# A change to a kernel

A Trainium2 kernel in raw Bass. Each change is traced through the code before it is run; then its result is given, and at the end why.

## The inputs

From the reference program:

~~~python
D_MODEL = 1024
BATCH = 1
SEQ = 1024
DEPTH = 1
DSA_HEADS = D_MODEL // 128
DSA_HEAD_DIM = 64
DSA_LATENT = D_MODEL // 8
IDX_HEADS = 4
IDX_DIM = 32
TOPK_MAX = 256
DIFF_HEADS = D_MODEL // 256
DIFF_QK_DIM = 64
DIFF_V_DIM = 2 * DIFF_QK_DIM
DSA_OUT = DSA_HEADS * DSA_HEAD_DIM
DIFF_OUT = DIFF_HEADS * DIFF_V_DIM
MIX_WIDTH = DSA_OUT + DIFF_OUT
IN_SPLITS = (DSA_HEADS * DSA_HEAD_DIM,
             DSA_LATENT,
             IDX_HEADS * IDX_DIM,
             IDX_DIM,
             IDX_HEADS,
             DIFF_HEADS * 2 * DIFF_QK_DIM,
             DIFF_HEADS * 2 * DIFF_QK_DIM,
             DIFF_HEADS * DIFF_V_DIM)
IN_WIDTH = sum(IN_SPLITS)
Q_BLOCK = 128
N_GROUPS = 4
EXPERTS_PER_GROUP = 8
N_EXPERTS = N_GROUPS * EXPERTS_PER_GROUP
EXPERT_TOPK = 2
D_EXPERT = D_MODEL // 4
EPS = 1e-6
kernel_name = "hybrid_dsa_diffattn_hmoe_block"
_drawn_inputs = setup_inputs
def setup_inputs(seed: int = 0) -> dict:
    key = jax.random.key(seed)
    ks = jax.random.split(key, 26)
    f32 = jnp.float32
    D = D_MODEL
    def nrm(k, shape, std):
        return jax.random.normal(k, shape, f32) * std
    def gain(k, shape):
        return 1.0 + 0.05 * jax.random.normal(k, shape, f32)
    return {
        "x": nrm(ks[0], (BATCH, SEQ, D), 1.0),
        "c": nrm(ks[1], (BATCH, D), 1.0),
        "w_ada": nrm(ks[2], (DEPTH, D, 6 * D), 0.5 * D ** -0.5),
        "b_ada": nrm(ks[3], (DEPTH, 6 * D), 0.02),
        "g_attn": gain(ks[4], (DEPTH, D)),
        "w_in": nrm(ks[5], (DEPTH, D, IN_WIDTH), D ** -0.5),
        "g_kv": gain(ks[6], (DEPTH, DSA_LATENT)),
        "w_uk": nrm(ks[7], (DEPTH, DSA_HEADS, DSA_LATENT, DSA_HEAD_DIM), DSA_LATENT ** -0.5),
        "w_uv": nrm(ks[8], (DEPTH, DSA_HEADS, DSA_LATENT, DSA_HEAD_DIM), DSA_LATENT ** -0.5),
        "lam_q1": nrm(ks[9], (DEPTH, DIFF_QK_DIM), 0.1),
        "lam_k1": nrm(ks[10], (DEPTH, DIFF_QK_DIM), 0.1),
        "lam_q2": nrm(ks[11], (DEPTH, DIFF_QK_DIM), 0.1),
        "lam_k2": nrm(ks[12], (DEPTH, DIFF_QK_DIM), 0.1),
        "g_sub": gain(ks[13], (DEPTH, DIFF_V_DIM)),
        "w_out": nrm(ks[14], (DEPTH, MIX_WIDTH, D), MIX_WIDTH ** -0.5),
        "g_moe": gain(ks[15], (DEPTH, D)),
        "w_group": nrm(ks[16], (DEPTH, D, N_GROUPS), D ** -0.5),
        "b_group": nrm(ks[17], (DEPTH, N_GROUPS), 0.01),
        "w_router": nrm(ks[18], (DEPTH, D, N_EXPERTS), D ** -0.5),
        "b_router": nrm(ks[19], (DEPTH, N_EXPERTS), 0.01),
        "w_gate": nrm(ks[20], (DEPTH, N_EXPERTS, D, D_EXPERT), D ** -0.5),
        "w_up": nrm(ks[21], (DEPTH, N_EXPERTS, D, D_EXPERT), D ** -0.5),
        "w_down": nrm(ks[22], (DEPTH, N_EXPERTS, D_EXPERT, D), D_EXPERT ** -0.5),
        "g_final": gain(ks[23], (D,)),
    }
def setup_inputs(seed=0):
    import zlib
    import numpy as np
    out = dict(_drawn_inputs(seed))
    spreads = {}
    factors = {'g_kv': 7.386,
     'lam_q1': 8.0,
     'lam_k1': 8.0,
     'lam_k2': 43.744,
     'g_sub': 5.134,
     'g_moe': 3.457,
     'b_group': 8.0,
     'b_router': 8.0,
     'lam_q2': 8.0}
    for name, (base, spread) in spreads.items():
        noise = np.random.default_rng([zlib.crc32(name.encode()), seed]).standard_normal(out[name].shape)
        drawn = base * np.exp(spread * noise) if base else spread * noise
        out[name] = __import__('jax').numpy.asarray(drawn.astype(out[name].dtype))
    for name, factor in factors.items():
        out[name] = (out[name] * factor).astype(out[name].dtype)
    return out
~~~

## The kernel

This version passes the check below. Parts that the changes do not touch are left out, as marked.

~~~python
import math
from contextlib import ExitStack
import concourse.bass as bass
from concourse import mybir
F32 = mybir.dt.float32
I32 = mybir.dt.int32
U32 = mybir.dt.uint32
ALU = mybir.AluOpType
ACT = mybir.ActivationFunctionType
AX_X = mybir.AxisListType.X
P = 128
BANK = 512
def tile_at(i):
    return ("diff", "dsa")[i // 32], i // 8 % 4, 7 - i % 8
def groups_of(i):
# ... lines 16 to 21 stand in the diff
                 g_sub, w_out, g_moe, w_group, b_group, w_router, b_router, w_gate, w_up, w_down, g_final, out):
    _, S, D = x.shape
    T = S // P
    KC = D // P
    _, NH, LAT, DH = w_uk.shape
    DV = g_sub.shape[1]
    QD = lam_q1.shape[1]
# ... lines 29 to 33 left out
    IH = 4
    ID = 32
    OFF_LAT = NH * DH
    OFF_FQ = OFF_LAT + LAT + IH * ID + ID + IH
    NIDX = OFF_FQ - OFF_LAT
    DIFF = (w_in.shape[2] - OFF_FQ) // 3
    NDIFF = DIFF // DV
    TOPK = min(256, S // 4)
# ... lines 42 to 46 left out
    FIXED = 4
    WIDE = 10
    PAIRS = (NE - FIXED - WIDE) // 2
    EXTRA = 3
    RING = 5
    NOV = 21
    BODY = FIXED + WIDE + PAIRS
    NSTEP = BODY + EXTRA
# ... lines 55 to 66 stand in the diff
    while len(order) < BODY:
        order += [a for a in (next(wide, None), next(paired, None)) if a is not None]
    order += list(range(BODY, NSTEP))
    first_w, at = [], 0
    for tile in order:
        first_w.append(at)
        at += 2 if FIXED + WIDE <= tile < BODY else 1
    first_w.append(at)
    assert NSTEP % 2 == 0 and (NOV - EXTRA) % 2 == 0
    assert NH == 2 * UNITS and NDIFF == UNITS and DE == 256 and NE == 32 and NG == 4 and T0 == 2
    sel_tiles = list(range(T0, T))
    sc_off, at = {}, 0
    for t in sel_tiles:
        sc_off[t] = at
# ... lines 81 to 86 stand in the diff
    ctx = ExitStack()
    with ctx:
        def sb(name, shape, dt=F32):
            return ctx.enter_context(nc.sbuf_tensor(name, shape, dt))
        def sem(name):
            return ctx.enter_context(nc.semaphore(name))
        class Chain:
            def __init__(self, eng, s):
                self.eng, self.s, self.base, self.n = eng, s, 0, 0
            def __call__(self, ins):
                ins.then_inc(self.s, 1)
                self.n += 1
                self.eng.wait_ge(self.s, self.base + self.n)
            def loop(self, u, per):
                self.start = self.n if isinstance(self.base, int) and self.base == 0 else self.start
                self.base, self.n, self.per = self.start + u * per, 0, per
            def leave(self, times, late=0):
                assert self.n == self.per - late, (self.n, self.per, late)
                self.n, self.base = self.start + times * self.per - late, 0
        HT = sb("HT", [P, KC, S])
        QKV = sb("QKV", [P, 6 * 4096])
        X = sb("X", [P, 8192])
        SC = sb("SC", [P, SCW])
        BIAS = sb("BIAS", [P, 3, S])
        R = sb("R", [P, S])
        ident = sb("ident", [P, P])
        ones = sb("ones", [P, P])
        before = sb("before", [P, P])
# ... lines 115 to 124 left out
        gkv = sb("gkv", [P, LAT])
        gsub = sb("gsub", [P, DV])
        lam2 = sb("lam2", [P, 4])
        wuk = sb("wuk", [P, NH, DH])
        wuv = sb("wuv", [P, NH, DH])
        wgr = sb("wgr", [P, KC, NR])
# ... lines 131 to 136 stand in the diff
        rin = sb("rin", [P, 4, 2])
        osb = sb("osb", [P, 2, P])
        osq = sb("osq", [P, P])
# ... lines 140 to 146 left out
        eid = sb("eid", [P, NE], I32)
        tie = sb("tie", [P, NE])
        ovi = sb("ovi", [P, NOV + 2], I32)
        PS = ctx.enter_context(nc.psum_tensor("PS", [P, 8, BANK], F32))
        vrows = BIAS[0:MODC + 2 * KC, 0, 0:P]
        lamv = BIAS[:, 1, 0:4 * QD].rearrange("p (a n) -> p a n", a=4)
# ... lines 153 to 168 stand in the diff
        vf = QKV[:, 5 * 4096:6 * 4096]
        HF = HT[:, :, :].rearrange("p k n -> p (k n)")
        sc_buf = [X[:, 2 * S * n:2 * S * (n + 1)].rearrange("p (m n) -> p m n", m=2) for n in range(3)]
        PT = X[:, 6 * S:8 * S].rearrange("p (g n) -> p g n", g=4)
        wo = QKV[:, 3 * 4096:5 * 4096].rearrange("p (k n) -> p k n", k=KC)
        mod_rows = QKV[:, 5 * 4096:6 * 4096]
# ... lines 175 to 190 left out
        sel_tmp = [[BIAS[:, i, :] for i in range(3)], [X[:, S * i:S * (i + 1)] for i in (2, 3, 4)]]
        def dist(t):
            return R[:, S - P * (t + 1):S]
        consts, pchain = sem("consts"), sem("pchain")
        small_in = sem("small_in")
        x_in = [sem(f"x_in{i}") for i in range(T // 2)]
        ada_in = [sem(f"ada_in{i}") for i in range(4)]
        vec_in, acc_cols, ada_done, acc_rows, acc_pool, arow_ps, arow_sb = (
# ... lines 199 to 205 stand in the diff
        cols_ps, cols_sb, cexp_done, cact_done = sem("cols_ps"), sem("cols_sb"), sem("cexp_done"), sem("cact_done")
        sq_done, rstd_done, xn_done = sem("sq_done"), sem("rstd_done"), sem("xn_done")
        xt_ps, xt_act, xt_dve, aff_done = sem("xt_ps"), sem("xt_act"), sem("xt_dve"), sem("aff_done")
        wcopy = sem("wcopy")
        iqk_ps, iqk_sb, lat_ps, lat_sb, lat_sq, lat_rstd, ckv_done = (
            sem(n) for n in ("iqk_ps", "iqk_sb", "lat_ps", "lat_sb", "lat_sq", "lat_rstd", "ckv_done"))
        ckvT_ps, ckvT_sb = sem("ckvT_ps"), sem("ckvT_sb")
        ix_ps, ix_relu, ix_acc, ix_mask = sem("ix_ps"), sem("ix_relu"), sem("ix_acc"), sem("ix_mask")
        kv_ps, kv_sb, pj_ps, pj_sb = sem("kv_ps"), sem("kv_sb"), sem("pj_ps"), sem("pj_sb")
        dchain, sel_done = sem("dchain"), sem("sel_done")
        qk_done, bias_diff, bias_dsa, max_done, exp_done, probs_done = (
            sem(n) for n in ("qk_done", "bias_diff", "bias_dsa", "max_done", "exp_done", "probs_done"))
        tr_done, pt_act, pt_dve, pv_done = (sem(n) for n in ("tr_done", "pt_act", "pt_dve", "pv_done"))
        o_square, o_rstd, o_done, ot_done, ot_copied, half_copied = (
            sem(n) for n in ("o_square", "o_rstd", "o_done", "ot_done", "ot_copied", "half_copied"))
        wo_in, gf_in = sem("wo_in"), sem("gf_in")
        op_ps, x2_done, x2_sq, x2_rstd, h2_done = (
            sem(n) for n in ("op_ps", "x2_done", "x2_sq", "x2_rstd", "h2_done"))
        h2_out = [sem(f"h2_out{i}") for i in range(2)]
        h2T_ps, h2T_sb, lg_ps, lg_sb = (sem(n) for n in ("h2T_ps", "h2T_sb", "lg_ps", "lg_sb"))
        gexp_done, gmax_done, e2_in, e2_done, sel_ps, sel_in = (
            sem(n) for n in ("gexp_done", "gmax_done", "e2_in", "e2_done", "sel_ps", "sel_in"))
        oh_done, lst_ps, route_done = sem("oh_done"), sem("lst_ps"), sem("route_done")
        gu_in = [sem(f"gu_in{i}") for i in range(RING)]
        dn_in = [sem(f"dn_in{i}") for i in range(RING)]
        xg_in = [sem(f"xg_in{i}") for i in range(2)]
        y_out = [sem(f"y_out{i}") for i in range(2)]
        idx_done, t_ps, t_sb, gu_ps, sg_done, hid_done, ht_ps, ht_sb, dn_ps, y_sb, rows_out = (
            sem(n) for n in ("idx_done", "t_ps", "t_sb", "gu_ps", "sg_done", "hid_done", "ht_ps",
                             "ht_sb", "dn_ps", "y_sb", "rows_out"))
        yg_in = [sem(f"yg_in{i}") for i in range(4)]
        cb_done, fin_sq, fin_rstd, fin_done, fin_out = (
            sem(n) for n in ("cb_done", "fin_sq", "fin_rstd", "fin_done", "fin_out"))
# ... lines 239 to 247 left out
        hh_done, x2_half = sem("hh_done"), sem("x2_half")
# ... lines 249 to 267 left out
        def gate_up_load(sp, e, b):
            for dst, src in ((gu_at[b][:, 0:2048], wg_d), (gu_at[b][:, 2048:4096], wu_d)):
                sp.dma_start(dst, src[bass.ds(e, 1)].rearrange("o p n -> (o p) n")).then_inc(gu_in[b], 16)
# ... lines 271 to 277 stand in the diff
        @block.sync
        def _(sp):
            sp.dma_start(vrows[0:MODC, :], b_ada[0, 0:2 * D].rearrange("(j p) -> j p", p=P)).then_inc(vec_in, 16)
            for i, v in enumerate((c, g_attn)):
# ... lines 282 to 290 left out
            def b_load(r):
                sp.dma_start(brow[:, r % 2, :], b_ada[:, BANK * (4 + r):BANK * (5 + r)]).then_inc(b_in[r % 2], 16)
            for i in range(4):
                ada_load(i)
            for r in range(2):
                b_load(r)
            for i in range(4):
# ... lines 298 to 309 stand in the diff
                    ada_load(8 + r)
# ... lines 311 to 326 stand in the diff
                sp.wait_ge(row_out[i], 8 * NROW)
            sp.wait_ge(pv_done, GROUPS[NA // 2])
            sp.dma_start(mod_rows[:, 0:D], mod_dram[:, 0:D].partition_broadcast(P).rearrange("p o n -> p (o n)")
                         ).then_inc(vec_in, 16)
            sp.wait_ge(pv_done, GROUPS[NA])
            for t in range(T):
                sp.dma_start(XT[:, t, :], x_d[t]).then_inc(x_in[min(t, 1)], 16)
                if t == 0:
                    sp.dma_start(mod_rows[:, D:4 * D], mod_dram[:, D:4 * D].partition_broadcast(P).rearrange(
# ... lines 336 to 349 left out
            def store(n, row, b):
                sp.wait_ge(y_sb, n + 1)
                sp.dma_start(y_dram[bass.ds(row, P), :], ysb[b]).then_inc(y_out[b], 16)
            def expert_of(w):
                step = max(n for n in range(NSTEP) if first_w[n] <= w)
                tile, half = order[step], w - first_w[step]
# ... lines 356 to 388 left out
            with sp.Fori(0, (NOV - EXTRA) // 2) as i:
                for b in range(2):
                    with sp.If(n_ov > 2 * i + (b + EXTRA)):
# ... lines 392 to 395 left out
                        sp.wait_ge(y_out[b], i * 16 + 16 * (NSTEP // 2 + 1))
                        settle(sp)
            for b in range(2):
                sp.wait_ge(y_out[b], 16 * (NSTEP // 2))
# ... lines 400 to 405 left out
        def _(pool):
            link = Chain(pool, pchain)
            pool.memset(ident[:, :], 0.0).then_inc(pchain, 1)
# ... lines 409 to 413 left out
            pool.memset(ones[:, :], 1.0).then_inc(consts, 1)
# ... lines 415 to 425 left out
            pool.affine_select(out=R[:, :], in_=R[:, :], compare_op=ALU.is_ge, fill=NEG, base=S - P,
                               pattern=[[-1, S]], channel_multiplier=1).then_inc(consts, 1)
# ... lines 428 to 431 left out
            rstd(0, T, D).then_inc(rstd_done, 1)
            pool.wait_ge(wi_in, 16)
            for k in range(4):
                pool.tensor_copy(WIK[:, :, ID * k:ID * (k + 1)], WI[:, :, LAT + IH * ID:LAT + IH * ID + ID]
# ... lines 436 to 444 stand in the diff
                for j in range(KC):
                    pool.tensor_scalar(w[:, j, :], w[:, j, :], cact[:, j:j + 1], 0.0, ALU.mult, ALU.add
                                       ).then_inc(pchain, 1)
                link.n += KC
                pool.wait_ge(pchain, link.n)
                for n in (4, 2):
                    link(pool.tensor_tensor(w[:, 0:n, :], w[:, 0:n, :], w[:, n:2 * n, :], ALU.add))
                pool.tensor_tensor(w[:, 0, :], w[:, 0, :], w[:, 1, :], ALU.add).then_inc(acc_pool, 1)
            for r in (4, 5):
                chunk_sums(r)
# ... lines 455 to 468 stand in the diff
            def dsa_bias(j):
                i, m = NA // 2 + j // 2, j % 2
                _, u, t = tile_at(i)
                w = P * (t + 1)
                src = SC[:, sc_off[t]:sc_off[t] + w] if t >= T0 else dist(t)
                pool.wait_ge(max_done, NA + j - 2 if j >= 2 else 2 * T * (UNITS - 1))
# ... lines 475 to 482 left out
            for i, t in enumerate(sel_tiles):
                w = P * (t + 1)
                sc = SC[:, sc_off[t]:sc_off[t] + w]
                above, _, run = (a[:, 0:w] for a in sel_tmp[i % 2])
                pool.wait_ge(sel_kept, i + 1)
# ... lines 488 to 490 left out
            pool.wait_ge(sel_done, NS)
# ... lines 492 to 554 left out
            for t in range(T):
                pool.wait_ge(fin_sq, t + 1)
                rstd(3 * T + t, 1, D).then_inc(fin_rstd, 1)
# ... lines 558 to 560 left out
        def _(act):
# ... lines 562 to 571 left out
            act.activation(cexp[:, :], cols[:, MODC:MODC + KC], ACT.Exp, scale=-1.0).then_inc(cexp_done, 1)
            for t in range(T):
# ... lines 574 to 576 left out
                act.activation(BIAS[:, 2, :], XT[:, t, :], ACT.Square, accum_out=ss[:, t:t + 1]).then_inc(sq_done, 1)
            act.dma_start(wuk[:, :, :], w_uk[0].rearrange("h c d -> c h d")).then_inc(small_in, 16)
            act.dma_start(wuv[:, :, :], w_uv[0].rearrange("h c d -> c h d")).then_inc(small_in, 16)
# ... lines 580 to 582 left out
            for g in range(0, 2 * KC, 2):
                act.wait_ge(xt_ps, g + 1)
                act.activation(HT[:, g // 2, 0:BANK], PS[:, g % 4, :], ACT.Identity, bias=mod[:, g // 2:g // 2 + 1],
# ... lines 586 to 601 stand in the diff
                    act.wait_ge(lat_sq, t)
                act.activation(BIAS[:, 2, 0:LAT], X[:, 2 * S + LAT * t:2 * S + LAT * (t + 1)], ACT.Square,
                               accum_out=ss[:, T + t:T + t + 1]).then_inc(lat_sq, 1)
            for n in range(IH * NS):
                t = sel_tiles[n // IH]
                act.wait_ge(ix_ps, n + 1)
# ... lines 608 to 636 stand in the diff
                act.activation(sc, sc, ACT.Exp, bias=nmx[:, i % 4, m:m + 1], scale=-1.0,
                               accum_out=rs[:, i % 4, m:m + 1]).then_inc(exp_done, 1)
            def keep_turned(i, j):
# ... lines 640 to 644 left out
                act.activation(PT[:, g % 4, 0:w], PS[:, 4 + g % 2, 0:w], ACT.Copy).then_inc(pt_act, 1)
# ... lines 646 to 653 left out
            def copy_out(i):
                _, u, t = tile_at(i)
                act.wait_ge(ot_done, i + 1)
                act.activation(HT[:, UNITS + u, P * t:P * (t + 1)], PS[:, 6 + i % 2, 256:384], ACT.Copy
                               ).then_inc(ot_copied, 1)
            def copy_half(h):
                act.wait_ge(pv_done, GROUPS[NA // 2 + 4 * h + 4])
                act.activation(HT[:, h // 2, BANK * (1 - h % 2):BANK * (2 - h % 2)], PS[:, 6 + h % 2, :], ACT.Copy
                               ).then_inc(half_copied, 1)
# ... lines 663 to 669 stand in the diff
                    if not on_dve(GROUPS[i] + j):
                        keep_turned(i, j)
                if 2 <= i < NA // 2 + 2:
                    copy_out(i - 2)
                elif i > NA // 2 and i % 4 == 0:
# ... lines 675 to 745 left out
        def _(dve):
# ... lines 747 to 757 left out
            def ada_sums(b, count):
                w = ada[b]
# ... lines 760 to 762 left out
                                                  in1=w[:, 0, :], op0=ALU.mult, op1=ALU.add))
                dve.sem_inc(count, 1)
# ... lines 765 to 773 stand in the diff
                dve.wait_ge(ada_in[i], 16)
                ada_sums(i, acc_cols)
# ... lines 776 to 780 left out
            for g in range(1, 2 * KC, 2):
                dve.wait_ge(xt_ps, g + 1)
# ... lines 783 to 797 left out
            for t in range(T):
                dve.wait_ge(lat_ps, t + 1)
                dve.tensor_copy(ckv[:, LAT * t:LAT * (t + 1)], PS[:, 4 + t % 2, 0:LAT]).then_inc(lat_sb, 1)
                dve.tensor_scalar(iw[:, t, :], PS[:, 4 + t % 2, LAT:LAT + IH], IH ** -0.5, None, ALU.mult
                                  ).then_inc(lat_sb, 1)
            dve.wait_ge(lat_sb, 2 * T)
            for n in range(IH * NS):
                t, h = sel_tiles[n // IH], n % IH
                w = P * (t + 1)
                dst = SC[:, sc_off[t]:sc_off[t] + w]
                dve.wait_ge(ix_relu, n + 1)
                if h == 0:
                    dve.tensor_scalar(dst, RL[:, n % 2, 0:w], iw[:, t, h:h + 1], None, ALU.mult).then_inc(ix_acc, 1)
                else:
# ... lines 812 to 819 stand in the diff
                                         scalar=ss[:, T + t:T + t + 1], in1=gkv[:, :], op0=ALU.mult, op1=ALU.mult
                                         ).then_inc(ckv_done, 1)
# ... lines 822 to 855 stand in the diff
                sc = SC[:, sc_off[t]:sc_off[t] + w]
                above, on, run = (a[:, 0:w] for a in sel_tmp[i % 2])
                th = thr.bitcast(F32)[:, i:i + 1]
                if i >= 2:
                    dve.wait_ge(sel_done, i - 1)
                dve.tensor_scalar(above, sc, th, 0.0, ALU.is_gt, ALU.add, accum_out=cnt[:, 1, i:i + 1]
                                  ).then_inc(dchain, 1)
                link.n += 1
                link(dve.tensor_scalar(on, sc, th, None, ALU.is_equal))
                dve.tensor_scalar(cnt[:, 1, i:i + 1], cnt[:, 1, i:i + 1], -1.0, float(TOPK), ALU.mult, ALU.add
                                  ).then_inc(dchain, 1)
                link.n += 1
                link(dve.tensor_tensor_scan(run, dist(t), on, 0.0, ALU.max, ALU.add))
                dve.scalar_tensor_tensor(out=run, in0=run, scalar=cnt[:, 1, i:i + 1], in1=on, op0=ALU.is_le,
                                         op1=ALU.mult).then_inc(sel_kept, 1)
            def score(i, m):
# ... lines 872 to 879 left out
                c0 = S - w if i < NA // 2 else 0
# ... lines 881 to 884 left out
            def normalize(i):
# ... lines 886 to 893 left out
                dve.tensor_scalar(rin[:, r, 1:2], rin[:, r, 1:2], lam2[:, 0:1], None, ALU.mult).then_inc(dchain, 1)
# ... lines 895 to 905 left out
            def sub_norm(i):
# ... lines 907 to 910 left out
                dve.scalar_tensor_tensor(out=osb[:, b, :], in0=PS[:, 6 + b, 0:DV], scalar=oss[:, 2 + b:3 + b],
                                         in1=gsub[:, :], op0=ALU.mult, op1=ALU.mult).then_inc(o_done, 1)
            dve.wait_ge(sel_done, NS)
            for i in range(2):
# ... lines 915 to 921 stand in the diff
                    if on_dve(GROUPS[i] + j):
                        keep_turned(i, j)
# ... lines 924 to 937 left out
            for t in range(T + 2):
# ... lines 939 to 950 left out
                if t < T:
                    for h in range(2):
                        n = 2 * t + h
                        part = slice(BANK * h, BANK * (h + 1))
# ... lines 955 to 978 left out
            em, tmp, carry, ri, past = rbig[0], rbig[1], rbig[5], rbig[6], rbig[7]
# ... lines 980 to 1009 left out
            n_ov, ov_end, ov_base, key_e, place, cap, base, jump = (ovc[:, i, :] for i in range(8))
# ... lines 1011 to 1146 left out
        def _(pe):
# ... lines 1148 to 1150 left out
            pe.transpose(PS[:, 6, 0:nv], vrows, ident[0:nv, 0:nv]).then_inc(cols_ps, 1)
            pe.wait_ge(xn_done, T)
            for g in range(2 * KC):
                j, half = g // 2, g % 2
                if g >= 4:
                    pe.wait_ge(xt_act if half == 0 else xt_dve, (g - 4) // 2 + 1)
# ... lines 1157 to 1159 left out
                end.then_inc(xt_ps, 1)
# ... lines 1161 to 1170 left out
            for n in range(4):
                for j in range(KC):
                    end = pe.matmul(PS[:, n, :], WI[:, j, LAT:LAT + P] if n < 2 else WIK[:, j, :],
                                     HT[:, j, BANK * (n % 2):BANK * (n % 2 + 1)], start=(j == 0), stop=(j == KC - 1))
                end.then_inc(iqk_ps, 1)
            def ada_row(r):
                if r >= 4:
                    pe.wait_ge(acc_pool, r - 3)
                else:
# ... lines 1180 to 1187 stand in the diff
            for r in range(4):
                ada_row(r)
            for t in range(T):
                if t >= 2:
                    pe.wait_ge(lat_sb, 2 * (t - 1))
                for j in range(KC):
# ... lines 1194 to 1228 stand in the diff
                                     start=(j == 0), stop=(j == KC - 1))
                end.then_inc(pj_ps, 1)
            def project_rows(b, half):
                for i in range(4):
                    t = 4 * half + i
                    for j in range(KC):
# ... lines 1235 to 1254 stand in the diff
                kind, u, t = tile_at(i)
                w, n = P * (t + 1), score_bank(i)
                if i >= 1:
                    pe.wait_ge(max_done, score_banks_free(i))
                for c0 in range(0, w, BANK):
                    c1 = min(c0 + BANK, w)
# ... lines 1261 to 1272 left out
            def turn(i, j):
# ... lines 1274 to 1277 left out
                for m in range(1 if i < NA // 2 else 2):
                    for b in range(b0, b1):
                        c0 = P * (b - b0 + m * (b1 - b0))
# ... lines 1281 to 1283 left out
            def pv(i, j):
# ... lines 1285 to 1295 left out
                for b in range(b0, b1):
# ... lines 1297 to 1300 left out
                    for m in range(2):
                        c0, v0 = P * (b - b0 + m * (b1 - b0)), DH * (2 * u + m)
# ... lines 1303 to 1449 left out
~~~

## The check

Each version is built for the chip and then run in the instruction-level simulator with its race detector on. The run must end, and the outputs must be finite and agree with the reference within bounds. A version can fail by a data race, a semaphore race, a deadlock, NaN or inf, wrong values, a read of memory that it has not written, or a refusal by the build. The simulator fills memory that was never written with NaN and refuses most reads of bytes that still belong to an earlier tile.

## Change 1, to the kernel above

~~~diff
--- before.py
+++ after.py
@@ -16,6 +16,8 @@
     kind, _, t = tile_at(i)
     step = 4 if kind == "diff" else 2
     return [(b, min(b + step, t + 1)) for b in range(0, t + 1, step)]
+def behind(p):
+    return 3 + 9 * p // 5
 def on_dve(g):
     return g % 3 == 2
 def hybrid_layer(nc, x, c, w_ada, b_ada, g_attn, w_in, g_kv, w_uk, w_uv, lam_q1, lam_k1, lam_q2, lam_k2,
@@ -55,12 +57,14 @@
     NT = BODY + NOV
     MODC = 2 * KC
     NROW = 6 * D // BANK - 4
+    HALVES = 2 * (3 * DIFF + NH * DH) // P
+    KV = NH + T
     UNITS = 4
     NA = 2 * UNITS * T
     GROUPS = [0]
     for i in range(NA):
         GROUPS.append(GROUPS[-1] + len(groups_of(i)))
-    assert D == 1024 and S == 1024 and DH == 64 and QD == 64 and DV == 128 and LAT == 128
+    assert HALVES == 32 and KV == 16 and D == 1024 and S == 1024 and DH == 64 and QD == 64 and DV == 128 and LAT == 128
     wide = iter(range(FIXED, FIXED + WIDE))
     paired = iter(range(FIXED + WIDE, BODY))
     order = list(range(FIXED))
@@ -81,6 +85,8 @@
         at += P * (t + 1)
     SCW = at
     NS = len(sel_tiles)
+    ONACT = 2
+    ONDVE = NS - ONACT
     h2_dram = nc.dram_tensor("h2_rows", [S, D], F32, kind="Internal").ap()
     mod_dram = nc.dram_tensor("modulation_row", [1, NROW * BANK], F32, kind="Internal").ap()
     y_dram = nc.dram_tensor("expert_rows", [NT * P, D], F32, kind="Internal").ap()
@@ -131,6 +137,8 @@
         bgr = sb("bgr", [P, NR])
         iw = sb("iw", [P, T, IH])
         tk = sb("tk", [P, 6, NS], U32)
+        lim = sb("lim", [P, NS])
+        up = sb("up", [P, 8, ONACT], U32)
         cnt = sb("cnt", [P, 2, NS])
         nmx = sb("nmx", [P, 4, 2])
         rs = sb("rs", [P, 4, 2])
@@ -153,16 +161,15 @@
         ada = [QKV[:, 4096 * i:4096 * (i + 1)].rearrange("p (j n) -> p j n", j=KC) for i in range(4)]
         WI = QKV[:, 4 * 4096:4 * 4096 + KC * NIDX].rearrange("p (j n) -> p j n", j=KC)
         brow = QKV[0:1, 18720:18720 + 2 * BANK].rearrange("p (a n) -> p a n", a=2)
-        mrow = QKV[0:1, 22560:22560 + 2 * BANK].rearrange("p (a n) -> p a n", a=2)
+        mrow = [QKV[0:1, a:a + BANK] for a in (22560, 23072, 23584, 19744)]
         WIK = QKV[:, 5 * 4096:5 * 4096 + KC * P].rearrange("p (j n) -> p j n", j=KC)
         WD = QKV[:, 5 * 4096 + 1024:5 * 4096 + 1024 + KC * (LAT + IH)].rearrange("p (j n) -> p j n", j=KC)
         XT = X[:, :].rearrange("p (t d) -> p t d", t=T)
-        iqT = [X[:, S * i:S * (i + 1)] for i in (0, 5, 6, 7)]
+        iqT = X[:, 0:S]
         ikT = X[:, S:2 * S]
         ckvT, ckv = X[:, 0:S], X[:, 2 * S:3 * S]
         RL = X[:, 3 * S:5 * S].rearrange("p (a n) -> p a n", a=2)
         WS = X[:, 5 * S:7 * S].rearrange("p (a j n) -> p a j n", a=2, j=KC)
-        zero_rows = X[:, 7 * S:8 * S]
         k_at = {"dsa": 0, "diff": 4 * 4096}
         q_at = {"dsa": 2 * 4096, "diff": 3 * 4096}
         vd = QKV[:, 4096:2 * 4096].rearrange("p (t n) -> p t n", t=T)
@@ -199,7 +206,7 @@
             sem(n) for n in ("vec_in", "acc_cols", "ada_done", "acc_rows", "acc_pool", "arow_ps", "arow_sb"))
         b_in, row_out = [sem(f"b_in{i}") for i in range(2)], [sem(f"row_out{i}") for i in range(2)]
         oht_done, place_done = sem("oht_done"), sem("place_done")
-        iq_zero, sel_kept = sem("iq_zero"), sem("sel_kept")
+        sel_kept, trial_set, act_counted = sem("sel_kept"), sem("trial_set"), sem("act_counted")
         mod_rows_in, gmoe_in, rows_done = sem("mod_rows_in"), sem("gmoe_in"), sem("rows_done")
         wi_in, ws_in = sem("wi_in"), [sem(f"ws_in{i}") for i in range(2)]
         lam_ready, lam_exp, op_sb = sem("lam_ready"), sem("lam_exp"), sem("op_sb")
@@ -271,7 +278,7 @@
         def down_load(sp, e, b):
             sp.dma_start(dn_at[b], wd_d[bass.ds(e, 1)].rearrange("o p n -> (o p) n")).then_inc(dn_in[b], 16)
         eid_done = sem("eid_done")
-        passed, zero_done, fill_out = sem("passed"), sem("zero_done"), sem("fill_out")
+        passed = sem("passed")
         def settle(eng):
             eng.sem_inc(passed, 1)
         block = ctx.enter_context(nc.Block())
@@ -298,12 +305,12 @@
                 sp.wait_ge(ada_done, i + 1)
                 ada_load(4 + i)
             for r in range(NROW):
-                if r == 6:
-                    sp.wait_ge(ix_ps, IH * NS)
+                if r == 4:
+                    sp.wait_ge(xt_ps, 2 * KC)
                     for i in range(2):
                         sp.dma_start(WS[:, i], win_d[:, :, P * i:P * (i + 1)]).then_inc(ws_in[i], 16)
                 sp.wait_ge(arow_sb, r + 1)
-                sp.dma_start(mod_dram[:, BANK * r:BANK * (r + 1)], mrow[:, r % 2, :]).then_inc(row_out[r % 2], 16)
+                sp.dma_start(mod_dram[:, BANK * r:BANK * (r + 1)], mrow[r % 4]).then_inc(row_out[r % 2], 16)
                 if r + 2 < NROW:
                     b_load(r + 2)
                 if r + 4 < NROW:
@@ -311,16 +318,11 @@
             for i in range(2, 4):
                 sp.wait_ge(pj_ps, 2 * (i - 1))
                 sp.dma_start(WS[:, i % 2], win_d[:, :, P * i:P * (i + 1)]).then_inc(ws_in[i % 2], 16)
-            sp.wait_ge(zero_done, 1)
-            for j in range(NOV - 12):
-                sp.dma_start(y_dram[(BODY + j) * P:(BODY + j + 1) * P, :], zero_rows).then_inc(fill_out, 16)
             with sp.Fori(2, 8) as a:
                 for b in range(2):
                     sp.wait_ge(pj_ps, 4 * a + 2 * b - 2)
                     sp.dma_start(WS[:, b], win_d[:, :, bass.ds(a * (2 * P) + (OFF_FQ + P * (b - 4)), P)]
                                  ).then_inc(ws_in[b], 16)
-                    sp.dma_start(y_dram[bass.ds(a * (2 * P) + (BODY + NOV - 16 + b) * P, P), :], zero_rows
-                                 ).then_inc(fill_out, 16)
             sp.wait_ge(qk_done, NA)
             sp.dma_start(wo, w_out[0].rearrange("(k p) n -> p k n", p=P)).then_inc(wo_in, 16)
             for i in range(2):
@@ -436,9 +438,6 @@
                                  ).then_inc(wcopy, 1)
             pool.tensor_copy(WD[:, :, 0:LAT], WI[:, :, 0:LAT]).then_inc(wcopy, 1)
             pool.tensor_copy(WD[:, :, LAT:LAT + IH], WI[:, :, NIDX - IH:NIDX]).then_inc(wcopy, 1)
-            pool.wait_ge(xt_ps, 2 * KC)
-            for iq in iqT:
-                pool.memset(iq, 0.0).then_inc(iq_zero, 1)
             def chunk_sums(r):
                 w = ada[r % 4]
                 pool.wait_ge(ada_in[r % 4], 16 * (r // 4 + 2))
@@ -455,14 +454,12 @@
             pool.wait_ge(lat_sq, T)
             rstd(T, T, LAT).then_inc(lat_rstd, 1)
             chunk_sums(6)
+            chunk_sums(7)
             for i, t in enumerate(sel_tiles):
                 pool.wait_ge(ix_acc, IH * (i + 1))
                 diag = SC[:, sc_off[t] + P * t:sc_off[t] + P * (t + 1)]
                 pool.affine_select(out=diag, in_=diag, compare_op=ALU.is_ge, fill=LOW, base=0,
                                    pattern=[[-1, P]], channel_multiplier=1).then_inc(ix_mask, 1)
-            chunk_sums(7)
-            pool.wait_ge(ix_ps, IH * NS)
-            pool.memset(zero_rows, 0.0).then_inc(zero_done, 1)
             def diff_bias(u):
                 pool.tensor_scalar(BIAS[:, u % 2, :], R[:, :], 2.0 ** (-8 * (u + 1) / NDIFF), 0.0, ALU.mult, ALU.add
                                    ).then_inc(bias_diff, 1)
@@ -586,16 +583,10 @@
                                scale=sc1[:, g // 2:g // 2 + 1]).then_inc(xt_act, 1)
             act.wait_ge(lam_ready, 2)
             act.activation(lam2[:, 2:4], lam2[:, 0:2], ACT.Exp).then_inc(lam_exp, 1)
-            act.wait_ge(iq_zero, IH)
             for n in range(4):
                 act.wait_ge(iqk_ps, n + 1)
-                part = slice(BANK * (n % 2), BANK * (n % 2 + 1))
-                if n < 2:
-                    for h in range(IH):
-                        rows_h = slice(ID * h, ID * (h + 1))
-                        act.activation(iqT[h][rows_h, part], PS[rows_h, n, :], ACT.Copy).then_inc(iqk_sb, 1)
-                else:
-                    act.activation(ikT[:, part], PS[:, n, :], ACT.Copy).then_inc(iqk_sb, 1)
+                act.activation((iqT if n < 2 else ikT)[:, BANK * (n % 2):BANK * (n % 2 + 1)], PS[:, n, :], ACT.Copy
+                               ).then_inc(iqk_sb, 1)
             for t in range(T):
                 act.wait_ge(lat_sb, 2 * t + 2)
                 if t:
@@ -608,29 +599,52 @@
                 if n >= 2:
                     act.wait_ge(ix_acc, n - 1)
                 act.activation(RL[:, n % 2, 0:P * (t + 1)],
-                               PS[:, 2 * (n % 2):2 * (n % 2) + 2, :].rearrange("p a n -> p (a n)")[:, 0:P * (t + 1)],
+                               PS[:, 2 * (n % IH):2 * (n % IH) + 2, :].rearrange("p a n -> p (a n)")[:, 0:P * (t + 1)],
                                ACT.Relu, scale=ID ** -0.5).then_inc(ix_relu, 1)
-            for n in range(2):
-                act.wait_ge(ckvT_ps, n + 1)
-                act.activation(ckvT[:, BANK * n:BANK * (n + 1)], PS[:, 4 + n, :], ACT.Copy).then_inc(ckvT_sb, 1)
-            for n in range(2 * UNITS):
+            for r in range(4, NROW):
+                act.wait_ge(arow_ps, r + 1)
+                act.wait_ge(row_out[r % 2], 16 * (r // 2 - 1))
+                act.activation(mrow[r % 4], PS[0:1, 6 + r % 2, :], ACT.Copy).then_inc(arow_sb, 1)
+            def keep_projected(p):
+                if p == HALVES // 2:
+                    for i in range(2):
+                        act.wait_ge(row_out[i], 8 * NROW)
+                at = 2 * 4096 + BANK * p
+                act.wait_ge(pj_ps, p + 1)
+                act.activation(QKV[:, at:at + BANK], PS[:, p % 4, :], ACT.Copy, scale=DH ** -0.5 if p < HALVES // 2 else 1.0
+                               ).then_inc(pj_sb, 1)
+            def keep_kv(n):
+                dst = QKV[:, k_at["dsa"] + BANK * n:k_at["dsa"] + BANK * (n + 1)] if n < 2 * UNITS else vd[:, n - 2 * UNITS, :]
                 act.wait_ge(kv_ps, n + 1)
-                act.activation(QKV[:, k_at["dsa"] + BANK * n:k_at["dsa"] + BANK * (n + 1)], PS[:, 4 + n % 2, :], ACT.Copy).then_inc(kv_sb, 1)
-            for t in range(T):
-                act.wait_ge(kv_ps, 2 * UNITS + t + 1)
-                act.activation(vd[:, t, :], PS[:, 4 + t % 2, :], ACT.Copy).then_inc(kv_sb, 1)
-            for r in (6, 7):
-                act.wait_ge(arow_ps, r + 1)
-                act.wait_ge(row_out[r % 2], 16 * (r // 2))
-                act.activation(mrow[:, r % 2, :], PS[0:1, 6 + r % 2, :], ACT.Copy).then_inc(arow_sb, 1)
-            for i in range(2):
-                act.wait_ge(row_out[i], 8 * NROW)
-            for a0, a1, scale in ((0, 4, DH ** -0.5), (4, 8, 1.0)):
-                with act.Fori(a0, a1) as a:
-                    for n in range(4):
-                        act.wait_ge(pj_ps, 4 * a + n + 1)
-                        act.activation(QKV[:, bass.ds(a * (4 * BANK) + (2 * 4096 + BANK * n), BANK)], PS[:, n, :],
-                                       ACT.Copy, scale=scale).then_inc(pj_sb, 1)
+                act.activation(dst, PS[:, 4 + n % 2, :], ACT.Copy).then_inc(kv_sb, 1)
+            act.wait_ge(ix_acc, IH * NS)
+            act.wait_ge(ix_mask, NS)
+            for step in range(32):
+                act.wait_ge(trial_set, step + 1)
+                for k in range(ONACT):
+                    i, n = ONDVE + k, ONACT * step + k
+                    t = sel_tiles[i]
+                    w = P * (t + 1)
+                    if n >= 2:
+                        act.wait_ge(act_counted, n - 1)
+                    act.activation(RL[:, n % 2, 0:w], SC[:, sc_off[t]:sc_off[t] + w], ACT.Sign,
+                                   bias=tk[:, 4, i:i + 1].bitcast(F32), scale=-1.0, accum_out=cnt[:, 0, i:i + 1]
+                                   ).then_inc(act_counted, 1)
+                if step == 1:
+                    for n in range(2):
+                        act.wait_ge(ckvT_ps, n + 1)
+                        act.activation(ckvT[:, BANK * n:BANK * (n + 1)], PS[:, 4 + n, :], ACT.Copy
+                                       ).then_inc(ckvT_sb, 1)
+                for p in range(HALVES):
+                    if behind(p) == step:
+                        keep_projected(p)
+                        if 2 <= p < KV + 2:
+                            keep_kv(p - 2)
+            for p in range(HALVES):
+                if behind(p) >= 32:
+                    keep_projected(p)
+                    if 2 <= p < KV + 2:
+                        keep_kv(p - 2)
             def exp(i, m):
                 sc = sc_buf[i % 3][:, m, 0:P * (tile_at(i)[2] + 1)]
                 act.wait_ge(max_done, 2 * i + m + 1)
@@ -663,7 +677,6 @@
             for i in range(2):
                 for m in range(2):
                     exp(i, m)
-            act.wait_ge(fill_out, 16 * NOV)
             for i in range(NA):
                 n = len(groups_of(i))
                 for j in range(min(n, 2)):
@@ -765,9 +778,7 @@
             def keep_row(r):
                 dve.wait_ge(arow_ps, r + 1)
                 dve.wait_ge(b_in[r % 2], 16 * (r // 2 + 1))
-                if r >= 2:
-                    dve.wait_ge(row_out[r % 2], 16 * (r // 2))
-                dve.tensor_tensor(mrow[:, r % 2, :], PS[0:1, 6 + r % 2, :], brow[:, r % 2, :], ALU.add
+                dve.tensor_tensor(mrow[r % 4], PS[0:1, 6 + r % 2, :], brow[:, r % 2, :], ALU.add
                                   ).then_inc(arow_sb, 1)
             dve.wait_ge(cact_done, 1)
             for i in range(4):
@@ -812,8 +823,6 @@
                     dve.wait_ge(ix_acc, n)
                     dve.scalar_tensor_tensor(out=dst, in0=RL[:, n % 2, 0:w], scalar=iw[:, t, h:h + 1], in1=dst,
                                              op0=ALU.mult, op1=ALU.add).then_inc(ix_acc, 1)
-                if n in (19, 23):
-                    keep_row(4 if n == 19 else 5)
             dve.wait_ge(lat_rstd, 1)
             for t in range(T):
                 dve.scalar_tensor_tensor(out=ckv[:, LAT * t:LAT * (t + 1)], in0=ckv[:, LAT * t:LAT * (t + 1)],
@@ -822,34 +831,60 @@
             u_, bit, trial, mask, thr, keep = (tk[:, i, :] for i in range(6))
             link(dve.memset(u_.bitcast(F32), 0.0))
             link(dve.memset(bit.bitcast(F32), -0.0))
+            for i, t in enumerate(sel_tiles):
+                w = P * (t + 1)
+                dve.memset(lim[:, i:i + 1], float(w - TOPK if i < ONDVE else w - 2 * TOPK + 1)).then_inc(dchain, 1)
+            link.n += NS
             dve.wait_ge(ix_mask, NS)
-            def threshold(src, beside=None):
-                if beside is not None:
-                    beside.then_inc(dchain, 1)
-                    link.n += 1
+            def threshold(src, done, value):
                 link(dve.tensor_scalar(mask.bitcast(I32), src.bitcast(I32), 31, -1, ALU.arith_shift_right,
                                        ALU.bitwise_xor))
-                link(dve.scalar_tensor_tensor(out=thr.bitcast(I32), in0=mask.bitcast(I32), scalar=-2147483648,
-                                              in1=src.bitcast(I32), op0=ALU.bitwise_or, op1=ALU.bitwise_xor))
-            with dve.Fori(0, 8) as it:
-                link.loop(it, 4 * (6 + NS))
-                for _ in range(4):
-                    link(dve.tensor_tensor(trial, u_, bit, ALU.bitwise_or))
-                    threshold(trial, dve.tensor_scalar(bit, bit, 1, None, ALU.logical_shift_right))
-                    for i, t in enumerate(sel_tiles):
-                        w = P * (t + 1)
-                        if i >= 3:
-                            dve.wait_ge(dchain, link.base + (link.n + i - 2))
-                        dve.tensor_scalar(BIAS[:, i % 3, 0:w], SC[:, sc_off[t]:sc_off[t] + w],
-                                          thr.bitcast(F32)[:, i:i + 1], 0.0, ALU.is_ge, ALU.add,
-                                          accum_out=cnt[:, 0, i:i + 1]).then_inc(dchain, 1)
-                    link.n += NS
-                    dve.wait_ge(dchain, link.base + link.n)
-                    link(dve.tensor_scalar(keep, cnt[:, 0, :], float(TOPK), None, ALU.is_ge))
-                    settle(dve)
-                    link(dve.copy_predicated(u_, keep, trial))
-            link.leave(8)
-            threshold(u_)
+                dve.scalar_tensor_tensor(out=thr.bitcast(I32), in0=mask.bitcast(I32), scalar=-2147483648,
+                                         in1=src.bitcast(I32), op0=ALU.bitwise_or, op1=ALU.bitwise_xor
+                                         ).then_inc(done, 1)
+                dve.wait_ge(done, value)
+            for step in range(32):
+                link(dve.tensor_tensor(trial, u_, bit, ALU.bitwise_or))
+                threshold(trial, trial_set, step + 1)
+                for i, t in enumerate(sel_tiles[:ONDVE]):
+                    w = P * (t + 1)
+                    if i >= 3:
+                        dve.wait_ge(dchain, link.n + i - 2)
+                    dve.tensor_scalar(BIAS[:, i % 3, 0:w], SC[:, sc_off[t]:sc_off[t] + w],
+                                      thr.bitcast(F32)[:, i:i + 1], 0.0, ALU.is_lt, ALU.add,
+                                      accum_out=cnt[:, 0, i:i + 1]).then_inc(dchain, 1)
+                link.n += ONDVE
+                dve.tensor_scalar(bit, bit, 1, None, ALU.logical_shift_right).then_inc(dchain, 1)
+                link.n += 1
+                dve.wait_ge(dchain, link.n)
+                dve.wait_ge(act_counted, ONACT * (step + 1))
+                link(dve.tensor_tensor(keep, cnt[:, 0, :], lim[:, :], ALU.is_le))
+                link(dve.copy_predicated(u_, keep, trial))
+            threshold(u_, trial_set, 33)
+            for k in range(ONACT):
+                i, t = ONDVE + k, sel_tiles[ONDVE + k]
+                w = P * (t + 1)
+                dve.tensor_scalar(BIAS[:, k, 0:w], SC[:, sc_off[t]:sc_off[t] + w], thr.bitcast(F32)[:, i:i + 1], 0.0,
+                                  ALU.is_gt, ALU.add, accum_out=cnt[:, 0, i:i + 1]).then_inc(dchain, 1)
+            link.n += ONACT
+            ua = u_[:, ONDVE:NS]
+            lo, lo1, hi, carry, hi1, hi2, lo2, nxt = (up[:, i, :] for i in range(8))
+            for a, b, op in ((lo, 0xFFFF, ALU.bitwise_and), (hi, 16, ALU.logical_shift_right)):
+                dve.tensor_scalar(a, ua, b, None, op).then_inc(dchain, 1)
+            link.n += 2
+            dve.wait_ge(dchain, link.n)
+            link(dve.tensor_scalar(lo1.bitcast(I32), lo.bitcast(I32), 1, None, ALU.add))
+            link(dve.tensor_scalar(carry, lo1, 16, None, ALU.logical_shift_right))
+            link(dve.tensor_tensor(hi1.bitcast(I32), hi.bitcast(I32), carry.bitcast(I32), ALU.add))
+            link(dve.tensor_scalar(hi2, hi1, 16, None, ALU.logical_shift_left))
+            link(dve.tensor_scalar(lo2, lo1, 0xFFFF, None, ALU.bitwise_and))
+            link(dve.tensor_tensor(nxt, hi2, lo2, ALU.bitwise_or))
+            link(dve.tensor_scalar(keep[:, ONDVE:NS], cnt[:, 0, ONDVE:NS], float(TOPK), None, ALU.is_ge))
+            link(dve.copy_predicated(ua, keep[:, ONDVE:NS], nxt))
+            threshold(u_, trial_set, 34)
+            link(dve.tensor_scalar(mask.bitcast(I32), thr.bitcast(I32), 0x7FFFFFFF, None, ALU.bitwise_and))
+            link(dve.tensor_scalar(trial.bitcast(F32), mask.bitcast(I32), 8388608.0, None, ALU.is_ge))
+            link(dve.tensor_tensor(thr.bitcast(F32), thr.bitcast(F32), trial.bitcast(F32), ALU.mult))
             dve.wait_ge(ckvT_ps, 2)
             for i, t in enumerate(sel_tiles):
                 w = P * (t + 1)
@@ -915,7 +950,6 @@
                 for m in range(2):
                     score(i, m)
             normalize(0)
-            dve.wait_ge(fill_out, 16 * NOV)
             for i in range(NA):
                 n = len(groups_of(i))
                 for j in range(min(n, 2)):
@@ -1180,8 +1214,8 @@
                     pe.wait_ge(acc_rows, r + 1)
                 if r >= 2:
                     pe.wait_ge(arow_sb, r - 1)
-                end = pe.matmul(PS[0:1, 6 + r % 2, :], ones[:, 0:1], ada[r % 4][:, 0, :], start=True, stop=(r < 6))
-                if r >= 6:
+                end = pe.matmul(PS[0:1, 6 + r % 2, :], ones[:, 0:1], ada[r % 4][:, 0, :], start=True, stop=(r < 4))
+                if r >= 4:
                     pe.wait_ge(b_in[r % 2], 16 * (r // 2 + 1))
                     end = pe.matmul(PS[0:1, 6 + r % 2, :], ones[0:1, 0:1], brow[:, r % 2, :], start=False, stop=True)
                 end.then_inc(arow_ps, 1)
@@ -1194,35 +1228,24 @@
                     end = pe.matmul(PS[:, 4 + t % 2, 0:LAT + IH], HT[:, j, P * t:P * (t + 1)], WD[:, j, :],
                                      start=(j == 0), stop=(j == KC - 1))
                 end.then_inc(lat_ps, 1)
-            pe.wait_ge(iqk_sb, 2 * IH + 2)
-            for n in range(IH * NS):
-                t, h = sel_tiles[n // IH], n % IH
+            pe.wait_ge(iqk_sb, 4)
+            pe.wait_ge(lat_sb, 2 * T)
+            pe.wait_ge(arow_sb, 4)
+            for i, t in enumerate(sel_tiles):
                 w = P * (t + 1)
-                if n >= 2:
-                    pe.wait_ge(ix_relu, n - 1)
                 for c0 in range(0, w, BANK):
                     c1 = min(c0 + BANK, w)
-                    end = pe.matmul(PS[:, 2 * (n % 2) + c0 // BANK, 0:c1 - c0], iqT[h][:, P * t:P * (t + 1)],
-                                    ikT[:, c0:c1], start=True, stop=True)
-                end.then_inc(ix_ps, 1)
-                if n in (17, 21):
-                    ada_row(4 + (17, 21).index(n))
-            pe.wait_ge(ckv_done, T)
-            for n in range(2):
-                for i in range(4):
-                    end = pe.transpose(PS[:, 4 + n, P * i:P * (i + 1)], ckv[:, P * (4 * n + i):P * (4 * n + i + 1)],
-                                        ident[:, :])
-                end.then_inc(ckvT_ps, 1)
-            pe.wait_ge(ckvT_sb, 2)
-            for n in range(2 * UNITS):
-                if n >= 2:
-                    pe.wait_ge(kv_sb, n - 1)
-                pe.matmul(PS[:, 4 + n % 2, :], wuk[:, n // 2 * 2:n // 2 * 2 + 2, :].rearrange("p h d -> p (h d)"),
-                          ckvT[:, BANK * (n % 2):BANK * (n % 2 + 1)], start=True, stop=True).then_inc(kv_ps, 1)
-            for t in range(T):
-                pe.wait_ge(kv_sb, 2 * UNITS + t - 1)
-                pe.matmul(PS[:, 4 + t % 2, :], ckvT[:, P * t:P * (t + 1)],
-                          wuv[:, :, :].rearrange("p h d -> p (h d)"), start=True, stop=True).then_inc(kv_ps, 1)
+                    for h in range(IH):
+                        if i >= 1 and c0 == 0:
+                            pe.wait_ge(ix_relu, IH * (i - 1) + h + 1)
+                        rows_h = slice(ID * h, ID * (h + 1))
+                        end = pe.matmul(PS[:, 2 * h + c0 // BANK, 0:c1 - c0], iqT[rows_h, P * t:P * (t + 1)],
+                                        ikT[rows_h, c0:c1], start=True, stop=True)
+                        if c1 == w:
+                            end.then_inc(ix_ps, 1)
+            pe.wait_ge(ix_relu, IH * NS)
+            for r in range(4, NROW):
+                ada_row(r)
             def project(b, half):
                 for j in range(KC):
                     end = pe.matmul(PS[:, 2 * b + half, :], WS[:, b, j, :], HT[:, j, BANK * half:BANK * (half + 1)],
@@ -1235,20 +1258,36 @@
                         end = pe.matmul(PS[:, 2 * b + half, P * i:P * (i + 1)], HT[:, j, P * t:P * (t + 1)],
                                          WS[:, b, j, :], start=(j == 0), stop=(j == KC - 1))
                 end.then_inc(pj_ps, 1)
-            for r in (6, 7):
-                ada_row(r)
-            pe.wait_ge(ix_relu, IH * NS)
-            for b in range(2):
-                pe.wait_ge(ws_in[b], 16)
-                for half in range(2):
-                    project(b, half)
-            for a0, a1, what in ((1, 6, project), (6, 8, project_rows)):
-                with pe.Fori(a0, a1) as a:
-                    for b in range(2):
-                        pe.wait_ge(ws_in[b], a * 16 + 16)
-                        for half in range(2):
-                            pe.wait_ge(pj_sb, a * 4 + (2 * b + half - 3))
-                            what(b, half)
+            def turn_latent():
+                pe.wait_ge(ckv_done, T)
+                for n in range(2):
+                    for i in range(4):
+                        end = pe.transpose(PS[:, 4 + n, P * i:P * (i + 1)], ckv[:, P * (4 * n + i):P * (4 * n + i + 1)],
+                                            ident[:, :])
+                    end.then_inc(ckvT_ps, 1)
+            def keys_values(n):
+                if n < 2:
+                    pe.wait_ge(ckvT_sb, 2)
+                else:
+                    pe.wait_ge(kv_sb, n - 1)
+                if n < 2 * UNITS:
+                    pe.matmul(PS[:, 4 + n % 2, :], wuk[:, n // 2 * 2:n // 2 * 2 + 2, :].rearrange("p h d -> p (h d)"),
+                              ckvT[:, BANK * (n % 2):BANK * (n % 2 + 1)], start=True, stop=True).then_inc(kv_ps, 1)
+                else:
+                    t = n - 2 * UNITS
+                    pe.matmul(PS[:, 4 + n % 2, :], ckvT[:, P * t:P * (t + 1)],
+                              wuv[:, :, :].rearrange("p h d -> p (h d)"), start=True, stop=True).then_inc(kv_ps, 1)
+            for p in range(HALVES):
+                slab = p // 2
+                if p % 2 == 0:
+                    pe.wait_ge(ws_in[slab % 2], 16 * (slab // 2 + 1))
+                if p >= 4:
+                    pe.wait_ge(pj_sb, p - 3)
+                (project if slab < 12 else project_rows)(slab % 2, p % 2)
+                if p == 0:
+                    turn_latent()
+                elif 2 <= p < KV + 2:
+                    keys_values(p - 2)
             pe.wait_ge(kv_sb, 2 * UNITS + T)
             pe.wait_ge(pj_sb, 32)
             def qk(i):
~~~

### Trace

1. The diff, hunk by hunk.
- New helper `behind(p)`. New constants HALVES=32, KV=16, ONACT=2, ONDVE=4.
- New tiles `lim` [P,6] fp32 and `up` [P,8,2] uint32, 88 bytes per partition.
- `mrow` becomes four 512-wide slots, `iqT` one S-wide slice; `zero_rows` is gone.
- Semaphores: `iq_zero`, `zero_done`, `fill_out` go; `trial_set`, `act_counted` come.
- sp: WS slabs 0 and 1 load at r==4 after `xt_ps`; row stores use `mrow[r % 4]`; the y_dram zero fill goes.
- pool: the iqT memsets and zero memset go; `chunk_sums(7)` moves up.
- act: one copy per iqk bank; indexer reads banks 2*(n%4); rows 4..7 of the modulation; the search for two tiles by Sign, with projection copies between.
- dve: `keep_row` drops its `row_out` wait and rows 4, 5; the search is unrolled, with `lim`, an increment fix and a subnormal fix.
- pe: row-tiled indexer matmuls, ada rows 4..7, interleaved projection and K/V.

2. Slots of `mrow`. WI ends at 16384+8*292=18720. brow takes 18720..19744, and slot 3 takes 19744..20256, below WIK at 20480. WD ends at 21504+8*132=22560, so slots 0..2 take 22560..24096 of 24576. No overlap.

3. WS at r==4. XT covers all of X, and `sp.wait_ge(xt_ps, 2 * KC)` stands after the last transpose. The squares precede the normalisation that the transposes wait for. The old iqT slices at 5S..7S are gone. Nothing printed still holds X[5S:7S]; the load is ordered.

4. Indexer banks. Head h takes banks 2h and 2h+1, all eight. Does an older reader remain? Banks 0..3 are covered by `pe.wait_ge(iqk_sb, 4)`, 4 and 5 by `lat_sb, 2*T`, 6 and 7 by `arow_sb, 4`. Row tile h=0 writes only banks 0 and 1, h=3 only 6 and 7, so different row tiles of the indexer never share a bank; the Trainium skill's PSUM page says that different row tiles cannot access the same PSUM bank at the same time, and that software has to ensure synchronization between them. i=1, h=0 waits for ix_relu 1, i=5, h=3 for 20. The c0=512 chunk of h follows that wait. `ix_ps` counts h=0..3 in order, one per head at c1==w. WIK replicates the key four times, so `ikT[rows_h]` holds the key at partitions 32h. The operands match.

5. Rows on PE and DVE. PE r=4 waits acc_pool 1, arow_sb 3, b_in[0] 48; the bias is added by a second matmul with start=False, stop=True. b_load(4) is issued after arow_sb 3, so brow slot 0 has been read. b_load(6) follows arow_sb 5, after PE has read slot 0 for r=4. These close.

6. Reuse of `mrow`. Rows 0..3 write fresh slots, so the dropped DVE wait leaves no overwrite there. Row 4 goes to slot 0 again, after `act.wait_ge(row_out[r % 2], 16 * (r // 2 - 1))`: r=4 waits row_out[0]>=16, r=5 row_out[1]>=16, r=6 row_out[0]>=32, r=7 row_out[1]>=32. Who increments row_out[0]? The stores of rows 0, 2, 4, 6, each 16. For r=4 the store meant is row 0's.

Is row 2's store issued only after row 0's has landed? sp issues it after `sp.wait_ge(arow_sb, 3)`. That third increment is DVE's `keep_row(2)`, which now waits only arow_ps 3 and b_in[0]>=32. Before the change it also waited row_out[0]>=16, and this was what separated the two stores. PE's r=2 waits acc_rows and arow_sb 1, which say nothing about a landed store.

7. Could another event order them? b_load(2) is issued after store 0 on the same queue, and b_in[0]>=32 waits for it. But the DMA page says completion is not FIFO per issuing engine. PE's r=4 waits arow_sb 3, b_in[0] 48 and its acc_pool chain, none of them a wait on row_out. The body of `ada_load` is left out; its printed uses give no wait on row_out. The order is not established.

So at act r=4, the increments of stores 0 and 2 are both unordered on row_out[0]. The value 16 can come from store 2, or from a mixture of both stores' engine increments. The DMA page warns of exactly this: two DMAs in flight sharing one semaphore. The same holds at r=5 with rows 1 and 3, at r=6 with rows 0, 2, 4 for 32, and at r=7. The old act wait was `16 * (r // 2)`, 48 for r=6, all the stores issued so far, so it could not be met that way.

The consequence is a wait that different increments can meet.

8. The search. cnt for DVE tiles counts sc<th against w-256: the same as #ge>=256 for finite th. For act tiles Sign sums #lt-#gt = w-eq-2gt against w-511, so accept means 2gt+eq>=511. With one equal and gt=255 it accepts; with none and gt=255 it rejects. A tie pair gives 510, rejects, and the final u is one step low; then gt=256 and `nxt` steps it up. lo+1 stays below 2^24, so its fp32 add is exact.

9. Ordering in the search. act reads `tk[:, 4]` after trial_set step+1; DVE rewrites it only after act_counted 2*(step+1). cnt columns are read after the same wait. RL: act waits ix_acc 24 first, then act_counted n-1. `lim` is written before `link.n += NS` and waited on by the next link. Trial sets 33 and 34 meet no act wait. Sound.

10. Deadlock. behind(0)=3, behind(2)=6, behind(16)=31, behind(17)=33. Step 1 waits ckvT_ps 2, which needs project 0 and ckv_done, both independent of act's later steps. PE p=4 needs pj_sb 1 (act step 3) and kv_sb 1 (after p=2, step 6). PE p=31 needs pj_sb 28. Of act's work DVE waits act_counted only, and act's waits on other engines in the steps are on DVE's trial_set and, at some steps, on PE work behind it. keep_projected(16) also waits row_out 64, four stores each. No cycle.

11. Removed fill. The rows of y_dram past what is stored are no longer zero; the gathers that read them are left out. Waits on fill_out go with the increments. PT at X[6S:8S] loses its only zero reader. The unseen gather cannot decide.

12. Weighing. The search, the tiling and the slot placement hold. The `row_out` wait at act r=4 is the first fault: stores 0 and 2 are both unordered contributors to the count of 16, by issue structure and not by rare timing. The forecast is a semaphore race at `row_out`.

Verdict before the run: it fails with a semaphore race (chance of passing: 17 in 100).

### Result

The version failed with a semaphore race.

~~~text
SemaphoreRace: Activation (I-2305) waits for semaphore $120 row_out0 >= 16, which can be met by SP (I-75) (incremented it to 16) and also by SP (I-83) (incremented it to 32): on hardware the wait may pass after either.
~~~

## Trying a fix

Steps 6 and 7 found it: Activation I-2305 is row 4's wait on row_out0 >= 16; SP I-75 and I-83 are the stores of rows 0 and 2. The wait must count both. Restoring `16 * (r // 2)` also covers rows 5 to 7.

~~~diff
--- before.py
+++ after.py
@@ -604,5 +604,5 @@
             for r in range(4, NROW):
                 act.wait_ge(arow_ps, r + 1)
-                act.wait_ge(row_out[r % 2], 16 * (r // 2 - 1))
+                act.wait_ge(row_out[r % 2], 16 * (r // 2))
                 act.activation(mrow[r % 4], PS[0:1, 6 + r % 2, :], ACT.Copy).then_inc(arow_sb, 1)
             def keep_projected(p):
~~~

Rows 4 and 5 wait for 32, rows 6 and 7 for 48: every store already issued on that semaphore. The next store follows the wait through `arow_sb`, so it cannot supply a counted increment. Stores 2 and 3 need only DVE's rows, so no cycle arises, and all four `mrow` slots stay. The remaining risk is a fault hidden so far in the split search, the interleaved projection or the unwritten `y_dram` rows; the printed waits support the first two. Chance of passing: 76 in 100.

The patched version passed the check.

The run confirms that counting both stores removes the ambiguity with all four `mrow` slots kept; nothing was run on a chip. Row 4 reuses only store 0's slot, yet its wait now also counts store 2. "The wait must count both" is too strong: for row 4, an sp wait for 16 before store 2 would also do; rows 5 to 7 would need the like before stores 3, 4 and 5. "Stores 2 and 3 need only DVE's rows" passes over the left-out body of `ada_load`.

## Why change 1 failed

An uncounted increment that could also meet a wait is safe only when it is ordered after the wait or after the increments that the wait counted; store 2's was neither. The removed DVE wait used to supply the second order. The Trainium skill's page "DMA: Bandwidth & Descriptors" gives the chip's rule: engines finish independently, and two DMAs in flight on one semaphore can fill each other's count.

The trace in hindsight. The forecast was right. Steps 6 and 7 decided it, and on the ambiguous count they hold. Step 7 relied partly on the unseen body of `ada_load`; the message shows that nothing there orders the two stores. Step 11 left the removed zero fill open because the gathers are left out. The patched version passes without the fill, so on the check's inputs no read of an unwritten row was reported; other routings were not run.

To carry over. When more buffer slots let a writer drop its wait on a store's semaphore, check whether that wait also kept two stores on the same semaphore apart. If it did, and nothing else orders the later store's increment after the earlier store's or after the wait, a later wait for less than the total of the stores in flight is ambiguous.
